# A change to a kernel

A Trainium2 kernel in raw Bass. Each change is traced through the code before it is run; then its result is given, and at the end why.

## The inputs

From the reference program:

~~~python
D_MODEL = 2048
BATCH = 1
SEQ = 256
DEPTH = 1
CHUNK = 64
D_MIX = D_MODEL
D_A = D_MIX // 2
D_B = D_MIX - D_A
GROUP_DIM = 64
N_GROUPS_A = D_A // GROUP_DIM
N_GROUPS_B = D_B // GROUP_DIM
CONV_A_WIDTH = 3
CONV_B_WIDTH = 31
D_IN = 3 * D_A + 2 * D_B
D_FF = 4 * D_MODEL
EPS = 1e-6
HEAD_DIM = 128
H_A = 4
H_B = 6
H_C = 6
N_HEADS = H_A + H_B + H_C
H_SOFT = H_B + H_C
MIX_WIDTH = N_HEADS * HEAD_DIM
N_BRANCH = 3
D_FF_2 = -(-(8 * D_MODEL) // (3 * 256)) * 256
Q_BLOCK = 128
MOBA_BLOCK = 256
MOBA_TOPK = 3
MOBA_Q_CHUNK = 32
DILATIONS = ((128, 1), (512, 4), (2048, 16))
BAND_BLOCK = 128
N_BUCKETS = 32
MAX_DISTANCE = 2048
RMS_EPS = 1e-6
NEG_INF = -1e30
_drawn_inputs = setup_inputs
def setup_inputs(seed=0):
    out = dict(first_inputs(seed))
    for name, value in second_inputs(seed + 1).items():
        if name != "x":
            out[name + "_2"] = value
    return out
def setup_inputs(seed=0):
    import zlib
    import numpy as np
    out = dict(_drawn_inputs(seed))
    spreads = {}
    factors = {'ln_b_gain': 5.358,
     'ln_b_bias': 6.458,
     'mix_post_gain': 3.519,
     'mlp_pre_gain': 4.043,
     'mlp_post_gain': 4.452,
     'g_mix_2': 8.0,
     'q_gain_2': 8.0,
     'k_gain_2': 8.0,
     'g_ffn_2': 6.31}
    for name, (base, spread) in spreads.items():
        noise = np.random.default_rng([zlib.crc32(name.encode()), seed]).standard_normal(out[name].shape)
        drawn = base * np.exp(spread * noise) if base else spread * noise
        out[name] = __import__('jax').numpy.asarray(drawn.astype(out[name].dtype))
    for name, factor in factors.items():
        out[name] = (out[name] * factor).astype(out[name].dtype)
    return out
~~~

## The kernel

This version passes the check below. Parts that the changes do not touch are left out, as marked.

~~~python
from contextlib import ExitStack
import concourse.bass as bass
import numpy as np
from concourse import mybir
F32 = mybir.dt.float32
F32R = mybir.dt.float32r
U16 = mybir.dt.uint16
ACT = mybir.ActivationFunctionType
ALU = mybir.AluOpType
AX = mybir.AxisListType
P = 128
D = 2048
S = 256
TT = S // P
W = 512
NCH = D // W
RING = 4
KS = 2
KT = D // P
SPU = KT // KS
EPS = 1e-6
D_A = D // 2
K_A, K_B = 3, 31
# ... lines 24 to 32 left out
H_STICK, H_BLOCK, H_DIL = 4, 6, 6
H_SOFT = H_BLOCK + H_DIL
QSCALE = float(P) ** -0.5
LINE = 384
G_MIXPRE, G_MLPPRE, G_MIX2, G_FFN2 = 0, 16, 32, 48
# ... lines 38 to 44 stand in the diff
SUMS = ("T1", "T2", "T3", "T4")
UP = ("B11", (0, 2), "T2", (0, 3), "T3", (0, 4), "T1", (0, 5), "B21", (0, 6), "T4", (0, 7), "B22",
      (1, 2), (1, 3), (1, 4), (1, 5), (1, 6), (1, 7))
DOWN = ("B11", (0, 2), "T2", (0, 3), "T3", (1, 2), "T1", (1, 3), "B21", (0, 4), "T4", (0, 5), "B22",
        (1, 4), (1, 5), (0, 6), (0, 7), (1, 6), (1, 7))
# ... lines 50 to 55 stand in the diff
    def plain(self, n):
        for _ in range(n):
            self.kind.append((None, self.loads, None))
            self.loads += 1
# ... lines 60 to 66 stand in the diff
        for step in order:
            if isinstance(step, str):
                self.kind.append((step, None, len(self.quads)))
            else:
                self.plain(1)
        self.quads.append(name)
# ... lines 73 to 78 stand in the diff
def schedule():
    plan = Schedule()
    for name, n in (("in", 80), ("out", 32)):
        plan.begin(name)
        plan.plain(n)
    plan.begin("mlp")
    for b in range(MLP_BLOCKS):
        for i in range(2):
# ... lines 87 to 95 stand in the diff
            plan.pair_of_units(("ff", b, j), None if (b, j) == (0, 0) else UP)
        for i in range(2 if b < 2 else 1):
            plan.pair_of_units(("ff down", b, i), order_of(("ff down", b, i)))
# ... lines 99 to 101 left out
PLAN = schedule()
KIND, QUADS, G_PAIR = PLAN.kind, PLAN.quads, PLAN.pair
USE = {r: g for g, (form, r, _) in enumerate(KIND) if form is None}
# ... lines 105 to 111 stand in the diff
T_IN, T_N1, T_N2, T_ATT, T_FF = 0, 12, 20, 28, 32
S_X, S_YA, S_YB, S_N1, S_MLP, S_N2, S_O, S_M, S_N3, S_FF = 0, 8, 12, 16, 24, 56, 64, 80, 88, 96
# ... lines 114 to 120 stand in the diff
BR_SLOTS = (H_STICK // KS, H_BLOCK // KS, H_DIL // KS)
def build_program(nc, t):
    ctx = ExitStack()
    with ctx:
        base = -(-nc.sbuf_base // 32) * 32
        ctx.enter_context(nc.sbuf_tensor("arena", [P, 219 * 256], F32))
        def at(name, kb, shape, dt=F32):
            return nc.alloc_sbuf_tensor_at(name, shape, dt, offset=base + int(kb * 1024))
        def ps(name, shape):
            return ctx.enter_context(nc.psum_tensor(name, shape, F32))
        def sem(name):
            return ctx.enter_context(nc.semaphore(name))
        raw = at("raw", 0, [P, RING, KS, W])
        w_hi = at("w_hi", 16, [P, RING, KS, W], F32R)
        w_lo = at("w_lo", 32, [P, RING, KS, W], F32R)
        a_hi = at("a_hi", 48, [P, KT, S], F32R)
        a_lo = at("a_lo", 64, [P, KT, S], F32R)
        b_hi = at("b_hi", 80, [P, KT, S], F32R)
        b_lo = at("b_lo", 96, [P, KT, S], F32R)
# ... lines 140 to 160 left out
        planes, planesT, joined = {}, {}, {}
        for stage, kb in (("ff", 144), ("qk", 176), ("mix", 112)):
# ... lines 163 to 165 left out
        quad_raw = at("quad_raw", 156, [P, 5, KS, W])
        x_hi = at("x_hi", 176, [P, 4, KS, P], F32R)
        x_lo = at("x_lo", 180, [P, 4, KS, P], F32R)
        x_val = at("x_val", 176, [P, 2 * KS, S])
        x_sum = at("x_sum", 180, [P, 4, KS, P])
        xd_hi = at("xd_hi", 184, [P, 4, KS, P], F32R)
# ... lines 172 to 177 stand in the diff
        gain = at("gain", 176, [P, D])
        gate = at("gate", 176, [P, 3, TT, W])
        ev = at("ev", 188, [P, 2, TT, W])
# ... lines 181 to 211 left out
        acc = ps("acc", [P, 2, TT, W])
# ... lines 213 to 220 left out
        slot_used = sem("slot_used")
        evacuated = sem("evacuated")
        turned = sem("turned")
        split_hi = sem("split_hi")
        split_lo = sem("split_lo")
        took = sem("took")
        z_ready = sem("z_ready")
        planes_ready = sem("planes_ready")
        planes_turned = sem("planes_turned")
        join_done = sem("join_done")
# ... lines 231 to 255 left out
        h_ready = sem("h_ready")
# ... lines 257 to 280 left out
        quad_in = [sem(f"quad_in{i}") for i in range(4)]
        quad_sum = sem("quad_sum")
        x_val_ok = sem("x_val_ok")
# ... lines 284 to 289 stand in the diff
        mixed = sem("mixed")
        unit0_out = sem("unit0_out")
        unit1_out = sem("unit1_out")
# ... lines 293 to 302 left out
        w_out2 = t["w_out_2"][0].rearrange("(k p) n -> p k n", p=P)
# ... lines 304 to 328 left out
                                   ("prob", 2)):
                    n_dve += ops
                    att_dve_at[stage, n] = n_dve
# ... lines 332 to 337 stand in the diff
            return engine.tensor_scalar(convb[:, c, :], gT[:, c, 0:S], tap_weight(c, 0),
                                        cols[:, G_CBIAS + c:G_CBIAS + c + 1], ALU.mult, ALU.add)
        block = ctx.enter_context(nc.Block())
        @block.sync
        def _(sp):
            loads = [0]
            def load(src):
                r = loads[0]
                if r >= RING:
                    sp.wait_ge(lo_ready, USE[r - RING] + 1)
                sp.dma_start(raw[:, r % RING, 0:src.shape[1]], src).then_inc(landed[r % RING], 16)
                loads[0] += 1
            def ks(s):
                return slice(KS * s, KS * s + KS)
            def turn_planes(n, stage):
                if stage == "ff" and n:
                    sp.wait_ge(join_done, 2 * n)
                for tk in range(TT):
                    sp.wait_ge(planes_ready, 2 * n + tk + 1)
                    sp.dma_start(
                        planesT[stage].rearrange("p t k s -> p (t k) s")[:, :, tk * P:(tk + 1) * P],
                        planes[stage][:, tk].rearrange("p t c -> p (t c)"), transpose=True
                    ).then_inc(planes_turned, 16)
            def turn_head(i):
                for n in range(H_STICK, NH):
                    if ATT_SLOTS[n] + 2 * RING + 1 == i:
                        sp.wait_ge(p_parted, n - H_STICK + 1)
                        sp.wait_ge(took, K_ATT + n - H_STICK)
# ... lines 366 to 368 left out
            def load_xt(s):
                sp.dma_start(xt[:, ks(s), :], t["xT"][:, ks(s), :]).then_inc(xt_in[s], 16)
# ... lines 371 to 373 left out
            for u in range(10):
                for s in range(SPU):
# ... lines 376 to 381 left out
                    if u == 1 and s < NCH:
                        sp.dma_start(h[:, :, s], x_v[:, :, s]).then_inc(x_in[s], 16)
                if u == 1:
                    sp.dma_start(onehot[:, :], t["onehot"]).then_inc(line_in, 16)
                    sp.dma_start(lmask[:, :], t["lmask"]).then_inc(line_in, 16)
                    sp.dma_start(relb[:, :], t["rel_bias_2"]).then_inc(line_in, 16)
                    sp.dma_start(cols[:, KT:3 * P], t["cols"][:, KT:3 * P]).then_inc(cols_in, 16)
                    sp.dma_start(ident[:, :], t["ident"]).then_inc(ident_in, 16)
            for j in range(NCH // 2):
                for i in range(2 * SPU):
                    part, unit, s = i // SPU, i // RING % 2, i % RING
                    c0 = (2 * j + unit) * W
                    load(w_out[:, ks(part * RING + s), c0:c0 + W])
            def load_block(q, tile, src):
# ... lines 396 to 401 stand in the diff
                    g, order = G_PAIR[QUADS[q - 1]], order_of(QUADS[q - 1])
# ... lines 403 to 409 stand in the diff
                    c0 = b * D + (2 * i + unit) * W
                    return w_up[:, ks(s), c0:c0 + W]
                if stage == "down":
                    c0 = (2 * i + unit) * W
                    return w_down[:, b * KT + KS * s:b * KT + KS * s + KS, c0:c0 + W]
                if stage == "ff down":
                    c0 = (2 * i + unit) * W
                    return w_dn2[:, b * KT + KS * s:b * KT + KS * s + KS, c0:c0 + W]
                c0 = unit * FF2 + b * D + i * W
                return w_gu[:, ks(s), c0:c0 + W]
            def load_pair(name, following, turns):
                blocks = {6: 1, 8: 0, 10: 3, 11: 2}
                if name in QUADS:
                    order = order_of(name)
# ... lines 424 to 459 left out
            for j in range(1, NCH):
                for b in range(3):
                    for s in range(SPU):
                        if (b, s) == (1, 1):
                            turn_planes(X_M + j - 1, "mix")
                        c0 = (3 + b) * D + j * W
# ... lines 466 to 476 stand in the diff
                        [("ff", b, j) for j in range(FF_PAIRS[b])]
                        + [("ff down", b, i) for i in range(2 if b < 2 else 1)]]
            for name, following in zip(ff_pairs, ff_pairs[1:] + [None]):
# ... lines 480 to 491 left out
            for j in range(NCH - 1):
                sp.wait_ge(h_ready, 3 * NCH + j + 1)
                sp.dma_start(out_v[:, :, j], h[:, :, j]).then_inc(out_stored, 16)
            for tk in range(TT):
                sp.wait_ge(h_ready, 4 * NCH + tk)
                sp.dma_start(out_v[:, tk, NCH - 1], h[:, tk, NCH - 1]).then_inc(out_stored, 16)
            sp.wait_ge(out_stored, 16 * (NCH + 1))
        @block.tensor
        def _(pe):
            def slots(g0, u, s_from, s_to, hi, lo, split0=None, n=SPU, k0=0, pair=0, row=None):
                if s_from == 0 and not (isinstance(u, int) and u < 2):
                    pe.wait_ge(evacuated, u - 1)
                for s in range(s_from, s_to):
                    if row is not None:
                        pe.wait_ge(row_lo, row)
                    elif split0 is not None:
                        pe.wait_ge(split_lo, split0 + s + 1)
                    pe.wait_ge(lo_ready, g0 + (s + 1))
                    ring = (g0 + s) % RING
                    for k in range(KS):
                        if row is not None and k:
                            pe.wait_ge(split_lo, split0 + 1)
                        kt = k0 + KS * s + k
                        for tk in range(TT):
                            out = acc[:, pair, tk, :]
                            xh, xl = (part[:, kt, tk * P:(tk + 1) * P] for part in (hi, lo))
                            wh, wl = w_hi[:, ring, k, :], w_lo[:, ring, k, :]
                            nc.tensor.matmul(out, xh, wl, start=s == 0 and k == 0, stop=False)
                            nc.tensor.matmul(out, xh, wh, start=False, stop=False)
                            mm = nc.tensor.matmul(out, xl, wh, start=False,
                                                  stop=s == n - 1 and k == KS - 1)
                    mm.then_inc(slot_used, 1)
# ... lines 524 to 536 left out
            def turn(src, need, free=None, banks=turn_banks[0], need1=None):
                pe.wait_ge(*need)
                for g in range(2):
# ... lines 540 to 543 left out
                    for k in range(2):
                        for tk in range(TT):
                            c = (2 * g + k) * P
                            to = (banks[2 * g + k][:, tk * P:(tk + 1) * P] if len(banks) == 4 else
# ... lines 548 to 630 left out
            def block_product(g, out, x, start, stop):
# ... lines 632 to 638 left out
                mm.then_inc(slot_used, 1)
            def pair_slot(g, unit, s, hi, lo, fresh, last):
                pe.wait_ge(lo_ready, g + 1)
                for k in range(KS):
                    for tk in range(TT):
# ... lines 644 to 648 left out
                        mm = nc.tensor.matmul(out, xl, wh, start=False,
                                              stop=last and k == KS - 1)
                mm.then_inc(slot_used, 1)
# ... lines 652 to 657 stand in the diff
                def sum_of(n):
                    return sums[0][:, n], sums[1][:, n]
                operand = {"B11": tile(0, 0), "B21": tile(1, 0), "T4": tile(1, 1), "T1": sum_of(0),
# ... lines 661 to 663 left out
                if split0 is not None:
                    pe.wait_ge(split_lo, split0 + KS)
                pe.wait_ge(e1_out, q)
                pe.wait_ge(u2_made, q)
                pe.wait_ge(u3_made, q)
                pe.wait_ge(mixed, q)
# ... lines 670 to 676 stand in the diff
                        turn(zz, turned_unit)
                    if step in alone:
                        block_product(g + i, alone[step], operand[step], True, True)
                        continue
                    unit = shared[step][0] if step in shared else step[0]
                    if not any(bank[0] == unit for bank in opened):
                        pe.wait_ge(unit1_out if unit else unit0_out, outs(q))
                        pe.wait_ge(evacuated, units - 1 + unit)
# ... lines 685 to 689 left out
                    if split0 is not None:
                        pe.wait_ge(split_lo, split0 + step[1] + 1)
# ... lines 692 to 695 left out
            slots(G_MLP, U_MLP, SPU - 2, SPU, a_hi, a_lo, split0=S_N1)
            slots(G_MLP + SPU, U_MLP + 1, 0, SPU, a_hi, a_lo, pair=1)
            for b in range(MLP_BLOCKS):
# ... lines 699 to 711 stand in the diff
                for p_ in range(2):
                    g, u = G_QK + i * (2 * SPU) + p_ * SPU, U_QK + i * 2 + p_
                    slots(g, u, SPU - 2, SPU, a_hi, a_lo, pair=p_)
# ... lines 715 to 719 left out
            def attend(n):
# ... lines 721 to 745 left out
                if m >= 0:
# ... lines 747 to 752 left out
                    pe.wait_ge(split_lo, S_O + m)
# ... lines 754 to 763 left out
            def branches(g, u, pair0):
                s0 = 0
                for b, n in enumerate(BR_SLOTS):
                    slots(g + s0, u + b, 0, n, b_hi, b_lo, n=n, k0=KS * s0,
                          pair=(pair0 + b) % 2)
                    s0 += n
            pe.wait_ge(split_lo, S_O + NH)
            branches(G_B0, U_B0, 1)
            for j in range(1, NCH):
                g, u = G_J - 4 * SPU + j * (4 * SPU), U_J - 6 + j * 6
# ... lines 774 to 794 stand in the diff
                pe.wait_ge(h_ready, 3 * NCH + pair + 1)
                if pair == 0:
                    slots(g, u, 0, n, b_hi, b_lo, n=n)
# ... lines 798 to 801 left out
        def _(act):
            def use(g):
                form, r, q = KIND[g]
                if form is None:
                    act.wait_ge(landed[r % RING], 16 * (r // RING + 1))
                    src = raw[:, r % RING]
                else:
                    if form in SUMS:
# ... lines 810 to 816 stand in the diff
            def uses(g_from, g_to):
                for g in range(g_from, min(g_to, len(KIND))):
                    use(g)
            def ticks(g0, s_from, s_to):
                uses(g0 + s_from, g0 + s_to)
            def evacuate(pair, used, dst, n=None, func=ACT.Copy):
                act.wait_ge(slot_used, used)
                if n is None:
                    nc.scalar.activation(dst, acc[:, pair], func).then_inc(evacuated, 1)
                    return
                for tk in range(TT):
                    a_ = nc.scalar.activation(dst[:, tk], acc[:, pair, tk], func,
                                              scale=rs[:, n, tk:tk + 1])
                a_.then_inc(evacuated, 1)
            def split(turned0, dst, k0, gain0=None, banks=turn_banks[0]):
                for g in range(2):
                    act.wait_ge(turned, turned0 + (g + 1))
                    if gain0 is None:
                        nc.scalar.activation(dst[:, bass.ds(k0 + 2 * g, 2), :].rearrange(
                            "p k s -> p (k s)"), banks[g], ACT.Copy).then_inc(split_hi, 1)
                        continue
                    for k in range(2):
                        kt = k0 + 2 * g + k
                        src = (banks[2 * g + k][:, 0:S] if len(banks) == 4 else
# ... lines 841 to 846 left out
            def join_planes(n, stage, free):
                act.wait_ge(planes_turned, 32 * (n + 1))
                act.wait_ge(*free)
                for q in range(2):
                    nc.scalar.activation(
                        joined[stage][:, 2 * q:2 * q + 2, :].rearrange("p k s -> p (k s)").bitcast(
                            U16).rearrange("p (s t) -> p t s", t=2),
                        planesT[stage][:, :, 2 * q:2 * q + 2, :].rearrange("p t k s -> p t (k s)"),
                        ACT.Copy).then_inc(join_done, 1)
            def round_joined(n, stage, dst, k0, gain0=None):
                for q in range(2):
                    act.wait_ge(join_done, 2 * n + q + 1)
                    if gain0 is None:
                        nc.scalar.activation(dst[:, bass.ds(k0 + 2 * q, 2), :],
                                             joined[stage][:, 2 * q:2 * q + 2, :], ACT.Copy
                                             ).then_inc(split_hi, 1)
                        continue
                    for k in (2 * q, 2 * q + 1):
                        a_ = nc.scalar.activation(dst[:, k0 + k, :], joined[stage][:, k, :],
                                                  ACT.Copy,
                                                  scale=cols[:, gain0 + k0 + k:gain0 + k0 + k + 1])
                    a_.then_inc(split_hi, 1)
# ... lines 869 to 923 left out
            def take_product(i):
                dst, pad, c0 = (gT, K_B - 1, 4 * i) if i < 2 else (cvT, K_A - 1, 4 * (i - 2))
# ... lines 926 to 1009 left out
            def lead_copied(q):
                act.wait_ge(slot_used, G_PAIR[QUADS[q]] + 1)
                act.wait_ge(unit0_out, outs(q))
                act.wait_ge(u2_made, q)
                nc.scalar.activation(parts[:, 0], tp[:, 0, :], ACT.Copy).then_inc(e1_out, 1)
# ... lines 1015 to 1169 left out
            def merge(g, mstep0, z0, pair0):
                s0 = 0
                for b, n in enumerate(BR_SLOTS):
                    ticks(g, RING + s0, RING + s0 + n)
                    s0 += n
                    act.wait_ge(z_ready, z0)
# ... lines 1176 to 1179 left out
            for b in range(3):
                act.wait_ge(evacuated, U_B0)
                nc.scalar.activation(gate[:, b], gate[:, b], ACT.Sigmoid).then_inc(gated, 1)
            merge(G_B0, 0, 28, U_B0 % 2)
            for j in range(1, NCH):
                g = G_J - 4 * SPU + j * (4 * SPU)
                for b in range(3):
                    ticks(g, RING + b * SPU, RING + b * SPU + 5)
                    if b == 0:
# ... lines 1189 to 1194 stand in the diff
            def turn_mid(c):
# ... lines 1196 to 1214 stand in the diff
                    join_planes(X_FF + b * NCH + c, "ff", (split_lo, S_FF + b * (2 * NCH) + 2 * c))
                def rounded(c):
                    round_joined(X_FF + b * NCH + c, "ff", b_hi, 4 * c)
# ... lines 1218 to 1223 left out
                for j in range(FF_PAIRS[b]):
                    if (b, j) == (0, 0):
                        for i in range(2):
# ... lines 1227 to 1230 left out
                            else:
                                act.wait_ge(x_step, 4 * (2 + MLP_BLOCKS))
# ... lines 1233 to 1254 left out
                    if j == 1:
                        act.wait_ge(x_step, 4 * (3 + MLP_BLOCKS + b))
                        nc.scalar.activation(xd_hi[:, :], xd_sum[:, :], ACT.Copy).then_inc(x_hi_ok, 1)
# ... lines 1258 to 1275 left out
            uses(G_PAIR[LAST_FF] + 9, g + RING + n)
            act.wait_ge(z_ready, z + FF_PAIRS[2])
            evacuate(0, g + n, ev[:, 0])
# ... lines 1279 to 1286 stand in the diff
                    return
                form, q = SUM_AT[g]
# ... lines 1289 to 1315 stand in the diff
                block_sums(g)
            def ticks(g0, s_from, s_to):
                for s in range(s_from, s_to):
                    tick(g0, s)
            def uses(g_from, g_to):
                ticks(0, g_from, min(g_to, len(KIND)))
            def x_sums(n, val, to, ready):
                a11, a21 = val[:, 0:KS, 0:P], val[:, 0:KS, P:S]
                a12, a22 = val[:, KS:2 * KS, 0:P], val[:, KS:2 * KS, P:S]
                dve.wait_ge(*ready)
                nc.vector.tensor_tensor(to[:, 0], a21, a22, ALU.add).then_inc(x_step, 1)
                nc.vector.tensor_tensor(to[:, 2], a11, a21, ALU.subtract).then_inc(x_step, 1)
                dve.wait_ge(x_step, 4 * n + 1)
                nc.vector.tensor_tensor(to[:, 1], to[:, 0], a11, ALU.subtract).then_inc(x_step, 1)
                dve.wait_ge(x_step, 4 * n + 3)
                nc.vector.tensor_tensor(to[:, 3], a12, to[:, 1], ALU.subtract).then_inc(x_step, 1)
            def x_remainders(n, lo, total, hi):
                dve.wait_ge(x_hi_ok, n + 1)
                nc.vector.tensor_tensor(lo[:, :], total[:, :], hi[:, :].bitcast(F32), ALU.subtract
                                        ).then_inc(x_ok, 1)
            def x_values(split0):
                dve.wait_ge(split_hi, split0 + 2)
# ... lines 1338 to 1341 left out
            def second_sum(q):
                dve.wait_ge(e1_out, q + 1)
                dve.wait_ge(slot_used, G_PAIR[QUADS[q]] + 3)
                nc.vector.tensor_tensor(parts[:, 1], parts[:, 0], tp[:, 1, :], ALU.add
                                        ).then_inc(u2_made, 1)
            def third_sum(q):
                dve.wait_ge(u2_made, q + 1)
                dve.wait_ge(slot_used, G_PAIR[QUADS[q]] + 5)
                nc.vector.tensor_tensor(parts[:, 2], parts[:, 1], sc[:, :], ALU.add
                                        ).then_inc(u3_made, 1)
            def mix(q):
                dve.wait_ge(u3_made, q + 1)
                dve.wait_ge(slot_used, G_PAIR[QUADS[q]] + 7)
                nc.vector.tensor_tensor(parts[:, 1::2], parts[:, 1:3],
                                        po[:, :].unsqueeze(1).to_broadcast([P, 2, W]), ALU.add
                                        ).then_inc(mixed, 1)
            def unit_done(q, unit):
                order = order_of(QUADS[q])
# ... lines 1360 to 1388 left out
            def part_planes(stage, src, ready):
                dve.wait_ge(*ready)
                for tk in range(TT):
                    nc.vector.tensor_copy(planes[stage][:, tk], src[:, tk].bitcast(U16).rearrange(
                        "p (c t) -> p t c", t=2)).then_inc(planes_ready, 1)
            def split_joined(split0, stage, hi, lo, k0, gain0=None):
                for q in range(2):
                    dve.wait_ge(split_hi, split0 + (q + 1))
                    if gain0 is None:
                        nc.vector.tensor_tensor(lo[:, bass.ds(k0 + 2 * q, 2), :],
                                                joined[stage][:, 2 * q:2 * q + 2, :],
                                                hi[:, bass.ds(k0 + 2 * q, 2), :].bitcast(F32),
                                                ALU.subtract).then_inc(split_lo, 1)
                        continue
                    for k in (2 * q, 2 * q + 1):
                        v = nc.vector.scalar_tensor_tensor(
                            lo[:, k0 + k, :], joined[stage][:, k, :],
                            cols[:, gain0 + k0 + k:gain0 + k0 + k + 1],
                            hi[:, k0 + k, :].bitcast(F32), ALU.mult, ALU.subtract)
                    v.then_inc(split_lo, 1)
# ... lines 1409 to 1518 left out
            for u in range(10):
# ... lines 1520 to 1553 left out
                if u >= 8:
                    for g in range(2):
                        dve.wait_ge(turned, T_IN + u + (u - 8) + g + 1)
                        c0 = 4 * (u - 8) + 2 * g
# ... lines 1558 to 1568 left out
                    for g in range(2):
                        c0 = 4 * (u - 8) + 2 * g
# ... lines 1571 to 1667 left out
            def quad_segment(name, early, tail, own):
                b, i = name[1:]
                down = "down" in name[0]
# ... lines 1671 to 1809 left out
            def attend(n):
                def step(v):
# ... lines 1812 to 1814 left out
                parts = ((0, S), (S, 3 * P))
# ... lines 1816 to 1886 left out
            def merge(g, u, mstep0, pair0, j):
                s0 = 0
                for b, n in enumerate(BR_SLOTS):
# ... lines 1890 to 1892 left out
                    dve.wait_ge(evacuated, u + (b + 1))
                    if b == 0:
                        dve.wait_ge(planes_ready, j * 2 + 2 * X_M)
                        nc.vector.tensor_tensor(zz[:, :, :], gate[:, b], e_, ALU.mult
                                                ).then_inc(mstep, 1)
                        continue
                    nc.vector.tensor_tensor(e_, gate[:, b], e_, ALU.mult).then_inc(mstep, 1)
                    dve.wait_ge(mstep, mstep0 + 2 * b)
# ... lines 1901 to 1906 stand in the diff
                g, u = G_J - 4 * SPU + j * (4 * SPU), U_J - 6 + j * 6
                for b in range(3):
# ... lines 1909 to 1928 stand in the diff
                    dve.wait_ge(evacuated, U_FF + 2)
                    nc.vector.tensor_tensor(zz[:, :, :], ev[:, 0], ev[:, 1], ALU.mult
                                            ).then_inc(z_ready, 1)
                    return
                q = QUADS.index(("ff", b, j))
                dve.wait_ge(silu_done, sum(name[0] == "ff" for name in QUADS[:q + 1]))
# ... lines 1935 to 1938 left out
                v.then_inc(z_ready, 1)
# ... lines 1940 to 1942 left out
            for b in range(3):
# ... lines 1944 to 1946 left out
                def planes_of(c):
                    dve.wait_ge(planes_turned, 32 * (X_FF + b * NCH + c))
# ... lines 1949 to 2001 left out
                for i in range(2 if b < 2 else 0):
# ... lines 2003 to 2019 left out
                    dve.wait_ge(mixed, q + 1)
                    wide_add(wide[:, :, 2 * i], parts[:, 0::2]).then_inc(parts_added, 1)
                    uses(g + 16, g + 18)
# ... lines 2023 to 2030 stand in the diff
            second_sum(q)
            uses(g + 7, g + 9)
            split(S_FF + 2 * (2 * NCH) + 2 * (FF_PAIRS[2] - 1), b_hi, b_lo, 4 * (FF_PAIRS[2] - 1))
# ... lines 2034 to 2037 left out
            dve.wait_ge(mixed, q + 1)
            uses(g + 12, g + 13)
            onto_h(0, parts[:, 0::2]).then_inc(parts_added, 1)
            uses(g + 13, g + 15)
            onto_h(1, parts[:, 1::2]).then_inc(parts_added, 1)
            for unit in range(2):
# ... lines 2044 to 2046 left out
                dve.wait_ge(parts_added, added + unit + 1)
                onto_h(unit, acc[:, unit]).then_inc(h_ready, 1)
            g = PLAN.stage["ff last"]
            uses(last + RING, g + RING + n)
            dve.wait_ge(evacuated, U_FF + 3)
# ... lines 2052 to 2058 left out
        def _(pool):
# ... lines 2060 to 2108 left out
            for m in range(H_SOFT):
                if m >= 2:
                    pool.wait_ge(att_dve, att_dve_at["logits", H_STICK + m - 2])
                src = bass.AP(t["skew_dram"].tensor, m * P * LINE + P - 1, [[LINE - 1, P], [1, S]])
# ... lines 2113 to 2141 left out
def kernel(**inputs):
# ... lines 2143 to 2146 left out
    for name, value in [*[(n, inputs[n]) for n in NAMES], *laid_out(inputs).items(),
# ... lines 2148 to 2150 left out
        args[name] = nc.dram_tensor(name + "_dram", a.shape, mybir.dt.from_np(a.dtype),
                                    kind="ExternalInput").ap()
    args["out"] = nc.dram_tensor("out_dram", (1, S, D), F32, kind="ExternalOutput").ap()
    args["line_dram"] = nc.dram_tensor("line_dram", (H_SOFT, LINE), F32, kind="Internal").ap()
    args["skew_dram"] = nc.dram_tensor("skew_dram", (H_SOFT, P, LINE), F32, kind="Internal").ap()
# ... lines 2156 to 2158 left out
~~~

## The check

Each version is built for the chip and then run in the instruction-level simulator with its race detector on. The run must end, and the outputs must be finite and agree with the reference within bounds. A version can fail by a data race, a semaphore race, a deadlock, NaN or inf, wrong values, a read of memory that it has not written, or a refusal by the build. The simulator fills memory that was never written with NaN and refuses most reads of bytes that still belong to an earlier tile.

## Change 1, to the kernel above

~~~diff
--- before.py
+++ after.py
@@ -38,7 +38,7 @@
 G_CBIAS, G_LNG, G_LNB, G_CONVA = 64, 72, 80, 88
 G_CONVB = 112
 G_QG, G_KG = 360, 372
-U_IN, U_OUT, U_MLP, U_QK, U_V, U_G0, U_B0, U_J, U_OUT2, U_FF = 0, 10, 14, 18, 26, 30, 33, 36, 54, 58
+U_IN, U_OUT, U_MLP, U_QK, U_V, U_G0, U_B0, U_J, U_OUT2, U_FF = 0, 10, 14, 18, 26, 30, 33, 36, 54, 56
 MLP_BLOCKS = FF1 // D
 FF_PAIRS, FF_SLOTS = (4, 4, 3), (SPU, SPU, 6)
 FORM_TILE = {"B11": 0, "T2": 0, "T3": 1, "B21": 2, "B22": 3, "T1": 4, "T4": 4}
@@ -50,6 +50,9 @@
 QUAD = len(UP)
 LAST_MLP = ("down", MLP_BLOCKS - 1, 1)
 LAST_FF = ("ff down", 2, 0)
+MIXED_OUT = ("out2", 0, 0)
+MIX_ORDER = ((0, 2), (1, 2), (0, 3), (1, 3), (0, 4), (1, 4), "B11", (0, 5), "T2", (1, 5), "T3", (0, 6),
+             "T1", (1, 6), "B21", "T4", (0, 7), "B22", (1, 7))
 class Schedule:
     def __init__(self):
         self.kind, self.loads, self.pair, self.quads, self.stage = [], 0, {}, [], {}
@@ -60,7 +63,7 @@
     def begin(self, name):
         self.stage[name] = len(self.kind)
     def pair_of_units(self, name, order):
-        self.pair[name] = len(self.kind)
+        self.pair[name] = len(self.kind) + (order.index("B11") if order else 0)
         if order is None:
             self.plain(2 * SPU)
             return
@@ -73,6 +76,8 @@
 def slots_of(name):
     return FF_SLOTS[2] if name == LAST_FF else SPU
 def order_of(name):
+    if name == MIXED_OUT:
+        return MIX_ORDER
     if name == LAST_FF:
         return tuple(step for step in DOWN if isinstance(step, str) or step[1] < FF_SLOTS[2])
     return DOWN if "down" in name[0] and name != LAST_MLP else UP
@@ -87,9 +92,12 @@
             plan.pair_of_units(("up", b, i), None if (b, i) == (0, 0) else UP)
         for i in range(2):
             plan.pair_of_units(("down", b, i), order_of(("down", b, i)))
-    for name, n in (("qk", 64), ("v", 32), ("g0", 24), ("b0", 8), ("j", 96), ("out2", 32)):
+    for name, n in (("qk", 64), ("v", 32), ("g0", 24), ("b0", 8), ("j", 96)):
         plan.begin(name)
         plan.plain(n)
+    plan.begin("out2")
+    plan.pair_of_units(MIXED_OUT, MIX_ORDER)
+    plan.plain(2 * SPU)
     plan.begin("ff")
     for b in range(3):
         for j in range(FF_PAIRS[b]):
@@ -105,7 +113,7 @@
 G_IN, G_OUT, G_MLP, G_QK, G_V, G_G0, G_B0, G_J, G_OUT2, G_FF = (
     PLAN.stage[n] for n in ("in", "out", "mlp", "qk", "v", "g0", "b0", "j", "out2", "ff"))
 Q_FF = QUADS.index(("ff", 0, 1))
-Q_LAST = QUADS.index(LAST_MLP)
+Q_LAST, Q_OUT2 = QUADS.index(LAST_MLP), QUADS.index(MIXED_OUT)
 DOWNS = [name for name in QUADS if "down" in name[0]]
 SUM_AT = {G_PAIR[name] + i: (form, q) for q, name in enumerate(QUADS)
           for form, i in (("T1", -3), ("T2", 0), ("T3", 1), ("T4", 7))}
@@ -114,7 +122,7 @@
 K_QK, K_ATT = 8, 24
 X_MLP, X_QK, X_M, X_N3, X_FF = 0, 16, 24, 28, 32
 def outs(q):
-    return q - (q > Q_LAST)
+    return q - (q > Q_LAST) - (q > Q_OUT2)
 IN_COLS = [3 * D_A, 4 * D_A, 3 * D_A + W, 4 * D_A + W, D_A, 2 * D_A, D_A + W, 2 * D_A + W, 0, W]
 SSUM = (0, 2, 5, 7, 10, 12, 14)
 ATT_SLOTS = (7, 11, 15, 18, 22, 25, 27, 30, 32, 35, 37, 39, 42, 44, 47, 49, 52, 54)
@@ -172,6 +180,8 @@
         xd_lo = at("xd_lo", 207, [P, 4, KS, P], F32R)
         xd_sum = at("xd_sum", 207, [P, 4, KS, P])
         parts = at("parts", 211, [P, 4, W])
+        xo_hi = at("xo_hi", 124, [P, 4, KS, P], F32R)
+        out_tile = [at(f"out_tile{i}", kb, [P, KS, W]) for i, kb in enumerate((80, 96, 100, 84, 104))]
         qkT = at("qkT", 144, [P, 2 * NH, S])
         m_hi = at("m_hi", 144, [P, KT, S], F32R)
         m_lo = at("m_lo", 160, [P, KT, S], F32R)
@@ -284,6 +294,10 @@
         x_step = sem("x_step")
         x_hi_ok = sem("x_hi_ok")
         x_ok = sem("x_ok")
+        xo_step = sem("xo_step")
+        xo_hi_ok = sem("xo_hi_ok")
+        xo_ok = sem("xo_ok")
+        out_parts = sem("out_parts")
         e1_out = sem("e1_out")
         u2_made = sem("u2_made")
         u3_made = sem("u3_made")
@@ -332,6 +346,8 @@
         def att_points(u, i):
             slot = (u - U_V) * SPU + i
             return [ATT_SLOTS.index(slot)] if slot in ATT_SLOTS else []
+        def quad_tile(q, tile):
+            return out_tile[tile][:, :, :] if q == Q_OUT2 else quad_raw[:, tile]
         def tap_weight(c, k):
             return cols[:, G_CONVB + CT * k + c:G_CONVB + CT * k + c + 1]
         def tap_first(engine, c):
@@ -396,6 +412,8 @@
                 if q == 0:
                     sp.wait_ge(slot_used, G_MLP)
                     sp.wait_ge(h_ready, NCH)
+                elif q == Q_OUT2:
+                    sp.wait_ge(slot_used, G_OUT2 - BR_SLOTS[2] - (BR_SLOTS[1] if tile < 2 else 0))
                 elif q == Q_FF:
                     sp.wait_ge(slot_used, G_FF)
                 else:
@@ -403,7 +421,7 @@
                     last = ("T2", "T3", "B21", "B22")[tile]
                     sp.wait_ge(lo_ready, g + order.index(last) + 1)
                     sp.wait_ge(quad_sum, 4 * q)
-                sp.dma_start(quad_raw[:, tile], src).then_inc(quad_in[tile], 16)
+                sp.dma_start(quad_tile(q, tile), src).then_inc(quad_in[tile], 16)
             def pair_src(name, unit, s):
                 stage, b, i = name
                 if stage == "up":
@@ -466,11 +484,16 @@
                         load(w_in2[:, ks(s), c0:c0 + W])
                 for s in range(SPU):
                     load(w_br[:, ks(s), j * W:(j + 1) * W])
-            for j in range(NCH):
+            for k, (unit, s) in enumerate(step for step in MIX_ORDER if not isinstance(step, str)):
+                if k == 7:
+                    turn_planes(X_M + 3, "mix")
+                load(w_out2[:, ks(s), unit * W:(unit + 1) * W])
+                for tile in {2: (1, 0), 5: (3, 2)}.get(k, ()):
+                    c0 = tile % 2 * W
+                    load_block(Q_OUT2, tile, w_out2[:, ks(tile // 2), c0:c0 + W])
+            for j in range(2, NCH):
                 for s in range(SPU):
-                    if (j, s) == (1, 1):
-                        turn_planes(X_M + 3, "mix")
-                    if j > 1 and s == 0:
+                    if (j, s) in ((2, 5), (3, 2)):
                         turn_planes(X_N3 + j - 2, "mix")
                     load(w_out2[:, ks(s), j * W:(j + 1) * W])
             ff_pairs = [name for b in range(3) for name in
@@ -652,6 +675,7 @@
             def quad_pair(name, hi, lo, sums, formed, units, split0=None, turned_unit=None):
                 q, g = QUADS.index(name), G_PAIR[name]
                 order = order_of(name)
+                g -= order.index("B11")
                 def tile(half_, tk):
                     return (hi[:, KS * half_:KS * half_ + KS, tk * P:(tk + 1) * P],
                             lo[:, KS * half_:KS * half_ + KS, tk * P:(tk + 1) * P])
@@ -670,7 +694,7 @@
                 opened = set()
                 for i, step in enumerate(order):
                     if step == "T2":
-                        pe.wait_ge(x_ok, formed)
+                        pe.wait_ge(*formed)
                     if step == "T1" and turned_unit is not None:
                         pe.wait_ge(e1_out, q + 1)
                         pe.wait_ge(u2_made, q + 1)
@@ -699,13 +723,13 @@
                 for i in range(2):
                     if (b, i) == (0, 0):
                         continue
-                    quad_pair(("up", b, i), a_hi, a_lo, (x_hi, x_lo), 1, U_MLP + 2)
+                    quad_pair(("up", b, i), a_hi, a_lo, (x_hi, x_lo), (x_ok, 1), U_MLP + 2)
                 split0 = S_MLP + b * (2 * NCH)
                 for i in range(2):
-                    quad_pair(("down", b, i), b_hi, b_lo, (xd_hi, xd_lo), 2 + b, U_MLP + 2, split0)
-            pe.wait_ge(mixed, Q_FF)
-            pe.wait_ge(u3_made, Q_FF)
-            pe.wait_ge(e1_out, Q_FF)
+                    quad_pair(("down", b, i), b_hi, b_lo, (xd_hi, xd_lo), (x_ok, 2 + b), U_MLP + 2, split0)
+            pe.wait_ge(mixed, Q_LAST + 1)
+            pe.wait_ge(u3_made, Q_LAST + 1)
+            pe.wait_ge(e1_out, Q_LAST + 1)
             turn_residual(G_QK, U_QK, 1, S_N2)
             pe.wait_ge(split_lo, S_N2 + SPU)
             for i in range(NCH):
@@ -774,21 +798,23 @@
                 for b in range(3):
                     slots(g + b * SPU, u + b, 0, SPU, a_hi, a_lo, pair=b % 2)
                 branches(g + 3 * SPU, u + 3, 1)
-            for j in range(NCH):
-                split0 = S_M if j == 0 else None
-                slots(G_OUT2 + j * SPU, U_OUT2 + j, 0, SPU, m_hi, m_lo, split0=split0, pair=j % 2)
+            quad_pair(MIXED_OUT, m_hi, m_lo, (xo_hi, xd_lo), (xo_ok, 1), U_OUT2, S_M)
+            for unit in range(2):
+                pe.wait_ge(h_ready, 2 * NCH + unit + 1)
+                slots(G_OUT2 + QUAD + unit * SPU, U_OUT2 + unit, 0, SPU, m_hi, m_lo, pair=unit)
             for b in range(3):
                 for j in range(FF_PAIRS[b]):
                     if (b, j) != (0, 0):
-                        quad_pair(("ff", b, j), a_hi, a_lo, (x_hi, x_lo), 2 + MLP_BLOCKS, U_FF + 2)
+                        quad_pair(("ff", b, j), a_hi, a_lo, (x_hi, x_lo), (x_ok, 2 + MLP_BLOCKS),
+                              U_FF + 2)
                         continue
                     slots(G_FF, U_FF, 0, SPU, a_hi, a_lo, split0=S_N3)
                     slots(G_FF + SPU, U_FF + 1, 0, SPU, a_hi, a_lo, pair=1)
                 for i in range(2 if b < 2 else 0):
-                    quad_pair(("ff down", b, i), b_hi, b_lo, (xd_hi, xd_lo), 3 + MLP_BLOCKS + b,
+                    quad_pair(("ff down", b, i), b_hi, b_lo, (xd_hi, xd_lo), (x_ok, 3 + MLP_BLOCKS + b),
                               U_FF + 2, S_FF + b * (2 * NCH))
             n = FF_SLOTS[2]
-            quad_pair(LAST_FF, b_hi, b_lo, (xd_hi, xd_lo), 5 + MLP_BLOCKS, U_FF + 2,
+            quad_pair(LAST_FF, b_hi, b_lo, (xd_hi, xd_lo), (x_ok, 5 + MLP_BLOCKS), U_FF + 2,
                       S_FF + 2 * (2 * NCH), (z_ready, 32 + 2 * NCH + FF_PAIRS[2]))
             for pair in range(2):
                 g, u = PLAN.stage["ff last"] + pair * n, U_FF + 2 + pair
@@ -810,7 +836,7 @@
                         act.wait_ge(quad_sum, 4 * q + SUMS.index(form) + 1)
                     else:
                         act.wait_ge(quad_in[FORM_TILE[form]], 16 * (q + 1))
-                    src = quad_raw[:, FORM_TILE[form]]
+                    src = quad_tile(q, FORM_TILE[form])
                 if g >= RING:
                     act.wait_ge(slot_used, g - RING + 1)
                 nc.scalar.activation(w_hi[:, g % RING], src, ACT.Copy).then_inc(hi_ready, 1)
@@ -1189,6 +1215,9 @@
                         join_planes(X_M - 1 + j, "mix", (split_lo, S_M - 2 + j * 2))
                         round_joined(X_M - 1 + j, "mix", m_hi, j * 4 - 4)
                     ticks(g, RING + b * SPU + 5, RING + (b + 1) * SPU)
+                    if (j, b) == (1, 1):
+                        act.wait_ge(xo_step, 4)
+                        nc.scalar.activation(xo_hi[:, :], xd_sum[:, :], ACT.Copy).then_inc(xo_hi_ok, 1)
                     act.wait_ge(z_ready, j + 28)
                     evacuate(b % 2, g + (b + 1) * SPU, gate[:, b], 4, ACT.Sigmoid)
                 merge(g + 3 * SPU, j * 4, j + 28, 1)
@@ -1196,19 +1225,24 @@
                 join_planes(X_N3 + c, "mix", (split_lo, S_M + 8 + 2 * c))
                 round_joined(X_N3 + c, "mix", a_hi, 4 * c, G_FFN2)
                 squares(5, c, h[:, :, c], 38 + 2 * c)
-            for j in range(NCH):
-                g = G_OUT2 + j * SPU
-                ticks(g, RING, RING + 3)
-                if j == 0:
-                    join_planes(X_M + 3, "mix", (split_lo, S_M + 6))
-                    round_joined(X_M + 3, "mix", m_hi, 12)
-                else:
-                    turn_mid(j - 1)
-                ticks(g, RING + 3, RING + SPU)
-                act.wait_ge(z_ready, 32)
-                if j > 1:
-                    act.wait_ge(h_ready, 2 * NCH + j - 1)
-                evacuate(j % 2, g + SPU, ev[:, j % 2])
+            g = G_OUT2
+            uses(g + 4, g + 7)
+            join_planes(X_M + 3, "mix", (split_lo, S_M + 6))
+            round_joined(X_M + 3, "mix", m_hi, 12)
+            uses(g + 7, g + 11)
+            lead_copied(Q_OUT2)
+            uses(g + 11, g + 25)
+            turn_mid(0)
+            uses(g + 25, g + 29)
+            turn_mid(1)
+            uses(g + 29, g + QUAD + SPU + RING)
+            act.wait_ge(z_ready, 32)
+            evacuate(0, g + QUAD + SPU, ev[:, 0])
+            g += QUAD + SPU
+            uses(g + RING, g + RING + 3)
+            turn_mid(2)
+            uses(g + RING + 3, g + RING + SPU)
+            evacuate(1, g + SPU, ev[:, 1])
             for b in range(3):
                 z, n = 32 + b * NCH, FF_SLOTS[b]
                 def join(c):
@@ -1279,8 +1313,8 @@
             uses(g + RING + n, len(KIND))
         @block.vector
         def _(dve):
-            def block_sum(to, one, other):
-                nc.vector.tensor_tensor(quad_raw[:, to], quad_raw[:, one], quad_raw[:, other],
+            def block_sum(q, to, one, other):
+                nc.vector.tensor_tensor(quad_tile(q, to), quad_tile(q, one), quad_tile(q, other),
                                         ALU.subtract).then_inc(quad_sum, 1)
             def block_sums(g):
                 if g not in SUM_AT:
@@ -1289,27 +1323,30 @@
                 if form == "T1":
                     dve.wait_ge(quad_in[0], 16 * (q + 1))
                     dve.wait_ge(quad_in[1], 16 * (q + 1))
-                    if q:
-                        t4 = order_of(QUADS[q - 1]).index("T4")
+                    if q == Q_OUT2:
+                        dve.wait_ge(slot_used, G_OUT2)
+                    elif q:
+                        order = order_of(QUADS[q - 1])
+                        t4 = order.index("T4") - order.index("B11")
                         dve.wait_ge(lo_ready, G_PAIR[QUADS[q - 1]] + t4 + 1)
-                    block_sum(4, 1, 0)
+                    block_sum(q, 4, 1, 0)
                 elif form == "T2":
                     dve.wait_ge(quad_in[3], 16 * (q + 1))
                     dve.wait_ge(quad_sum, 4 * q + 1)
                     dve.wait_ge(lo_ready, g + 1)
-                    block_sum(0, 3, 4)
+                    block_sum(q, 0, 3, 4)
                 elif form == "T3":
                     dve.wait_ge(quad_sum, 4 * q + 2)
-                    block_sum(1, 3, 1)
+                    block_sum(q, 1, 3, 1)
                 else:
                     dve.wait_ge(quad_in[2], 16 * (q + 1))
                     dve.wait_ge(quad_sum, 4 * q + 3)
                     dve.wait_ge(lo_ready, g)
-                    block_sum(4, 2, 0)
+                    block_sum(q, 4, 2, 0)
             def tick(g0, s):
                 g = g0 + s
-                form, r, _ = KIND[g]
-                src = raw[:, r % RING] if form is None else quad_raw[:, FORM_TILE[form]]
+                form, r, q = KIND[g]
+                src = raw[:, r % RING] if form is None else quad_tile(q, FORM_TILE[form])
                 dve.wait_ge(hi_ready, g + 1)
                 nc.vector.tensor_tensor(w_lo[:, g % RING], src, w_hi[:, g % RING].bitcast(F32),
                                         ALU.subtract).then_inc(lo_ready, 1)
@@ -1901,6 +1938,19 @@
                     v = nc.vector.tensor_tensor(zz[:, :, :], zz[:, :, :], e_, ALU.add)
                     v.then_inc(*((z_ready, 1) if b == 2 else (mstep, 1)))
                 part_planes("mix", zz, (z_ready, j + 29))
+            def mixed_sums():
+                val = joined["mix"]
+                a11, a21 = val[:, 0:KS, 0:P], val[:, 0:KS, P:S]
+                a12, a22 = val[:, KS:2 * KS, 0:P], val[:, KS:2 * KS, P:S]
+                dve.wait_ge(join_done, 2 * (X_M + 1))
+                nc.vector.tensor_tensor(xd_sum[:, 0], a21, a22, ALU.add).then_inc(xo_step, 1)
+                nc.vector.tensor_tensor(xd_sum[:, 2], a11, a21, ALU.subtract).then_inc(xo_step, 1)
+                dve.wait_ge(xo_step, 1)
+                nc.vector.tensor_tensor(xd_sum[:, 1], xd_sum[:, 0], a11, ALU.subtract
+                                        ).then_inc(xo_step, 1)
+                dve.wait_ge(xo_step, 3)
+                nc.vector.tensor_tensor(xd_sum[:, 3], a12, xd_sum[:, 1], ALU.subtract
+                                        ).then_inc(xo_step, 1)
             dve.wait_ge(gated, 3)
             merge(G_B0, U_B0, 0, U_B0 % 2, 0)
             for j in range(1, NCH):
@@ -1909,20 +1959,64 @@
                     ticks(g, RING + b * SPU, RING + b * SPU + 5)
                     if b == 0:
                         split_joined(S_M - 2 + j * 2, "mix", m_hi, m_lo, j * 4 - 4)
+                    if (j, b) == (1, 0):
+                        mixed_sums()
+                    if (j, b) == (1, 2):
+                        dve.wait_ge(xo_hi_ok, 1)
+                        nc.vector.tensor_tensor(xd_lo[:, :], xd_sum[:, :], xo_hi[:, :].bitcast(F32),
+                                                ALU.subtract).then_inc(xo_ok, 1)
                     ticks(g, RING + b * SPU + 5, RING + (b + 1) * SPU)
                 merge(g + 3 * SPU, u + 3, j * 4, 1, j)
-            for j in range(NCH):
-                g = G_OUT2 + j * SPU
-                ticks(g, RING, RING + 3)
-                if j == 0:
-                    split_joined(S_M + 6, "mix", m_hi, m_lo, 12)
-                else:
-                    split_joined(S_N3 + 2 * j - 2, "mix", a_hi, a_lo, 4 * j - 4, G_FFN2)
-                ticks(g, RING + 3, RING + SPU)
-                dve.wait_ge(evacuated, U_OUT2 + j + 1)
-                nc.vector.tensor_tensor(h[:, :, j], h[:, :, j], ev[:, j % 2], ALU.add
-                                        ).then_inc(h_ready, 1)
-                part_planes("mix", h[:, :, j], (h_ready, 2 * NCH + j + 1))
+            def onto_h(c, what):
+                return nc.vector.tensor_tensor(h[:, :, c], h[:, :, c], what, ALU.add)
+            def mid_planes(c):
+                if c:
+                    dve.wait_ge(planes_turned, 32 * (X_N3 + c))
+                part_planes("mix", h[:, :, c], (h_ready, 2 * NCH + c + 1))
+            def mid_lo(c):
+                split_joined(S_N3 + 2 * c, "mix", a_hi, a_lo, 4 * c, G_FFN2)
+            g, q = G_OUT2, Q_OUT2
+            uses(g + 4, g + 7)
+            split_joined(S_M + 6, "mix", m_hi, m_lo, 12)
+            uses(g + 7, g + 13)
+            second_sum(q)
+            uses(g + 13, g + 15)
+            third_sum(q)
+            uses(g + 15, g + 17)
+            dve.wait_ge(u3_made, q + 1)
+            onto_h(0, parts[:, 0::2]).then_inc(out_parts, 1)
+            uses(g + 17, g + 18)
+            mix(q)
+            uses(g + 18, g + 19)
+            dve.wait_ge(mixed, q + 1)
+            onto_h(1, parts[:, 1::2]).then_inc(out_parts, 1)
+            uses(g + 19, g + 20)
+            dve.wait_ge(slot_used, g + MIX_ORDER.index((0, SPU - 1)) + 1)
+            dve.wait_ge(out_parts, 1)
+            onto_h(0, acc[:, 0]).then_inc(h_ready, 1)
+            uses(g + 20, g + 21)
+            mid_planes(0)
+            uses(g + 21, g + 22)
+            dve.wait_ge(slot_used, g + MIX_ORDER.index((1, SPU - 1)) + 1)
+            dve.wait_ge(out_parts, 2)
+            onto_h(1, acc[:, 1]).then_inc(h_ready, 1)
+            uses(g + 22, g + 25)
+            mid_planes(1)
+            uses(g + 25, g + 26)
+            mid_lo(0)
+            uses(g + 26, g + 30)
+            mid_lo(1)
+            uses(g + 30, g + QUAD + SPU + RING)
+            dve.wait_ge(evacuated, U_OUT2 + 1)
+            onto_h(2, ev[:, 0]).then_inc(h_ready, 1)
+            mid_planes(2)
+            g += QUAD + SPU
+            uses(g + RING, g + RING + 3)
+            mid_lo(2)
+            uses(g + RING + 3, g + RING + SPU)
+            dve.wait_ge(evacuated, U_OUT2 + 2)
+            onto_h(3, ev[:, 1]).then_inc(h_ready, 1)
+            mid_planes(3)
             def gated_product(b, j):
                 dve.wait_ge(planes_ready, 2 * X_FF + b * (2 * NCH) + 2 * j)
                 if (b, j) == (0, 0):
@@ -2023,8 +2117,6 @@
                     wide_add(wide[:, :, 2 * i + 1], parts[:, 1::2]).then_inc(parts_added, 1)
                     uses(g + 18, g + 19)
                     down_out(name, q, g)
-            def onto_h(c, what):
-                return nc.vector.tensor_tensor(h[:, :, c], h[:, :, c], what, ALU.add)
             gated_product(2, FF_PAIRS[2] - 1)
             q, g, added = QUADS.index(LAST_FF), G_PAIR[LAST_FF], 2 * DOWNS.index(LAST_FF)
             uses(g + 4, g + 7)
~~~

### Trace

1. The diff, hunk by hunk.
 - Constants: `U_FF` 58→56; `MIXED_OUT`, `MIX_ORDER`; `G_PAIR` now points at the "B11" step; `order_of`.
 - Schedule: out2 becomes one mixed quad plus 16 plain slots.
 - `Q_OUT2`; `outs(q)` subtracts one more.
 - SBUF: `xo_hi` at 124 KB, `out_tile` at 80, 96, 100, 84, 104 KB. Semaphores `xo_step`, `xo_hi_ok`, `xo_ok`, `out_parts`.
 - Sync: `load_block` case for `Q_OUT2`; the out2 load loop; moved `turn_planes` calls on "mix".
 - Tensor: `quad_pair` takes `formed` as a pair; `mixed`/`u3_made`/`e1_out` waits use `Q_LAST + 1`; out2 by quad, then two plain units.
 - Scalar: `quad_tile` source, `xo_hi` copy at (1,1), new out2 sequence.
 - Vector: `block_sum` with q, `mixed_sums`, `xd_lo` remainder at (1,2), new out2 sequence; `onto_h` moved up.

2. Schedule numbers. `UP` has 7 strings and 12 pairs, so `QUAD` is 19. `MIX_ORDER` places B11 at 6, T2 8, T3 10, T1 12, (1,6) 13, B21 14, T4 15, (0,7) 16, B22 17, (1,7) 18: 19 steps. With g = G_OUT2, `G_PAIR` = g+6. Relative to B11, T2/T3/T1 are +2/+4/+6, so the waits +1, +3, +5, +7 in `lead_copied`, `second_sum`, `third_sum` and `mix` name the right products. `SUM_AT` gives T1 at g+3, T2 at g+6, T3 at g+7, T4 at g+13. T2 overwrites tile 0 after `lo_ready` g+7 (B11 split); T4 overwrites tile 4 after g+13 (T1 split). Consistent.

3. Do the tiles overwrite live b planes? Each kt takes 1 KB. Tile 0 (80–84) and tile 1 (96–100) hold kt 0–3, branch 0; they wait `slot_used` G_OUT2−6, past its 2 slots. Tiles 2 (100–104) and 3 (84–88) hold kt 4–7, branch 1, and wait G_OUT2−3. Tile 4 (104–108) is written by Vector after `dve.wait_ge(slot_used, G_OUT2)`. The Trainium skill states that matmuls complete in program order, so the counts cover all matmul readers; Vector's reads of `b_hi` come before the `split_lo` S_O+NH that Tensor waits for ahead of the branches. Closed.

4. Does `mixed_sums` read `joined["mix"]` after it may be rewritten? `split_joined` at j=1 has already raised `split_lo` to S_M+2, which is what the next join waits for. However, Scalar executes `act.wait_ge(xo_step, 4)` at (1,1), before that join at j=2. All four sums are complete. Closed. `xd_lo` shares bytes with `xd_sum`, and its writer waits `xo_hi_ok`, after Scalar's read. Tensor waits `(xo_ok, 1)` before T2. What else lived at 207 KB in this stage is in left-out lines.

5. PSUM. The j loop's last units 52 and 53 use pairs 0 and 1; the quad opens unit 0 at `evacuated` 53 and unit 1 at 54. Vector reads `acc[:, 0]` after `slot_used` g+17 and `acc[:, 1]` after g+19; the plain units wait `h_ready` 9 and 10. The first ff unit waits `evacuated` 55, i.e. unit 54. `outs(Q_FF)` drops the quads that raise no `unit_out`. Closed.

6. Deadlock? Tick g+3 on Vector needs tiles 0 and 1, loaded after k=2, and loads k=0–3, all before the turn at k=7. That turn needs the `planes_ready` that follows the j=3 merge, reachable. PE steps (0,2)…(1,5) need `split_lo` up to S_M+6, done in j=3; (0,6) needs S_M+7, which `split_joined(S_M + 6, ...)` supplies before tick g+7. The turn before load g+24 needs `mid_planes(0)`, issued after tick g+20. No cycle appears in the printed lines.

7. `h` and `parts`. `onto_h(0, parts[:, 0::2])` waits `u3_made`; `onto_h(1, ...)` waits `mixed`; the second adds wait `out_parts` 1 and 2. The Trainium skill warns that Vector program order does not make a read-after-write safe; these waits supply the order.

8. The mix planes in the new out2 order. X_N3 = 28. `planes["mix"]`, `planesT["mix"]` and `joined["mix"]` are indexed by stage only: one buffer each.
 - Chunk 0: `mid_planes(0)` after tick g+20; Sync turns it at (2,5), before load g+24, raising `planes_turned` to 32·29 = 928.
 - Scalar: `uses(g + 11, g + 25)`, then `turn_mid(0)`, whose `join_planes` waits `planes_turned` 928 and `split_lo` S_M+8, then reads all of `planesT["mix"]` in two activations.
 - Vector: `uses(g + 22, g + 25)`, then `mid_planes(1)`, which waits `planes_turned` 32·(28+1) = 928. Only after tick g+25 does `mid_lo(0)` wait on `split_hi`.
 - Sync: turns chunk 1 at (3,2), writing `planesT["mix"]` by DMA.

9. Is that second DMA ordered after Scalar's join of chunk 0? `turn_planes(X_N3 + 1, "mix")` waits `planes_ready` 59, then 60. Those come from `mid_planes(1)`, released by the same value 928 that releases Scalar's join; the release does not depend on the join. The `join_done` wait is guarded by `if stage == "ff" and n`, so it does not run for "mix".

10. Do the loads ahead of it supply the order? Load (3,1) is g+28 and waits for the load four earlier, g+24: `lo_ready` ≥ g+25. That needs Scalar's use of g+24, which stands before `turn_mid(0)`. Load (3,2), which would need use g+25 and hence follow the join in Scalar's order, is issued after the turn. The count stops one slot short. The `h_ready` wait inside `mid_planes(1)` concerns `onto_h(1, acc[:, 1])`, also not behind the join.

11. How did the removed loop hold this? There Vector ran `split_joined(S_N3 + 2 * j - 2, ...)`, behind `split_hi` and so behind the join, before `part_planes("mix", h[:, :, j], ...)`. The new `if c: dve.wait_ge(planes_turned, ...)` protects `planes` only, not `planesT`. So the write of `planesT["mix"][..., 0:P]` by the first transpose of chunk 1 and Scalar's read of the same columns for chunk 0 are unordered.

12. Remaining chunks. `mid_planes(2)` follows `mid_lo(1)`, which waits `split_hi` after join 1, and `mid_planes(3)` follows `mid_lo(2)`: both keep the order. Chunk 0 after X_M+3 is held by `split_joined(S_M + 6, ...)`. Only chunk 1 is exposed. `joined` is protected by the `split_lo` argument of `join_planes`.

13. Weighing. Tile aliasing, sums, PSUM units and counts close on quoted waits. The missing order between Scalar's chunk-0 join and Sync's chunk-1 transpose follows from printed lines on every schedule, even if the DMA's latency would usually let the read finish first. The forecast is a data race on `planesT["mix"]`, reported by the race detector.

Verdict before the run: it fails with a data race (chance of passing: 9 in 100).

### Result

The version failed with a data race.

~~~text
RaceCondition: Single-core race (core 0)
WRITE(planesT_mix_87) without proper synchronization with prior op READ(planesT_mix_87) which is Activation instruction #1301, but this WRITE is only synchronized with Activation instructions through #1300. The current op is SDMA packets on HWDGE queue of SP (qSPDynamicHW) engines 0,1,2,3,4,5,6,7,8,9,10,11,12,13,14,15 (#705 on engine 0).
Prior Instruction I-17882 : ACT Activation wait:S[split_lo]>=88 out=[dt.uint16@joined_mix_88_set:[[2048, 128], [1, 2], [2, 512]]] in=[dt.uint16@planesT_mix_87_set:[[2048, 128], [1024, 2], [1, 512]], 0, 1, 0] func=ActivationFunctionType.Copy  update:S[join_done]++1
Current Instruction I-1621 :  SP DmaTransposeAnt wait:S[planes_ready]>=59 out=[dt.uint16@planesT_mix_87_set:[[2048, 128], [256, 8], [1, 128]]] in=[dt.uint16@planes_mix_86_set:[[2048, 128], [1, 1024]]] tile_src_rows=16 tile_src_cols=128  update:S[planes_turned]+=16
~~~

## Trying a fix

Steps 8 to 11 found this fault. `split_lo` 88 is S_M+8, so Activation #1301 is a read in `turn_mid(0)`'s join; the SP transpose waiting `planes_ready` 59 is the first for X_N3+1. The transpose needs `join_done` 58; waiting in `turn_planes` covers every later mid chunk.

~~~diff
--- before.py
+++ after.py
@@ -367,5 +367,5 @@
                 return slice(KS * s, KS * s + KS)
             def turn_planes(n, stage):
-                if stage == "ff" and n:
+                if n and (stage == "ff" or n > X_N3):
                     sp.wait_ge(join_done, 2 * n)
                 for tk in range(TT):
~~~

For n = 29 Sync now waits `join_done` 58, which both Scalar reads of chunk 0 must raise, so both transposes follow them. That join needs `planes_turned` 928 and slots through g+24, whose load is issued earlier, so no cycle appears. Chunks 2 and 3 wait 60 and 62, already implied by the split order. Scalar alone raises the count in the printed lines. The main risk is a second fault in left-out lines, such as aliasing of the new tiles or a reuse of `parts`. Chance of passing: 77 in 100.

The patched version passed the check.

The run confirms the missing wait and the cycle-free forecast in the simulator; the patched version was not run on a chip. The patch cures the fault. It gives up the overlap of chunk 1's transposes with Scalar's join of chunk 0, and Sync's later loads queue behind that wait. The waits for chunks 2 and 3 repeat an order that `mid_lo(1)` and `mid_lo(2)` already give, so no run tests them alone.

## Why change 1 failed

The deciding rule is the message's: a write must be ordered, by a wait or through a chain of waits, after another engine's earlier reads of the same bytes. In the passing kernel, `split_joined(S_N3 + 2 * j - 2, ...)` waited on `split_hi`, raised after the join, before `part_planes("mix", h[:, :, j], ...)`. The Trainium skill says that engines synchronize only through semaphores, so a chip could also read mixed chunks (not run).

The trace in hindsight. Steps 8 to 11 decided it and hold; the cause is right. Recounted: load (2,5) is g+24, (3,1) is g+28 and (3,2) is g+29. "The count stops one slot short" agrees with the run. Step 4 left the earlier contents at 207 KB to left-out lines; the repair does not touch them and the patched version passed, which settles this for the simulator only. The order claims of steps 3 to 7 also stand unchanged in the patched version. The repair's condition covers chunks 2 and 3 too, so that run does not test step 12's claim for them; it rests on the printed `mid_lo(1)` and `mid_lo(2)` before `mid_planes(2)` and `mid_planes(3)`. No second fault was named.

To carry over. When a change moves the producer of the next chunk ahead of work on the previous one, check that the next write of each single buffer in the chain is ordered, directly or through other waits, after its last reader: a wait that frees the first buffer need not free the buffer that the DMA writes next.
